# A change to a kernel

A Trainium2 kernel in raw Bass. Each change is traced through the code before it is run; then its result is given, and at the end why.

## The inputs

From the reference program:

~~~python
D_MODEL = 1024
BATCH = 1
SEQ = 256
DEPTH = 2
N_ATTN = (DEPTH + 1) // 2
N_LRU = DEPTH // 2
N_DENSE = (DEPTH + 1) // 2
N_MOE = DEPTH // 2
N_HEADS = 8
HEAD_DIM = D_MODEL // N_HEADS // 2
V_DIM = 2 * HEAD_DIM
Q_BLOCK = 128
SCALE = HEAD_DIM ** -0.5
NEG_INF = -1e30
NUM_BUCKETS = 32
MAX_EXACT = NUM_BUCKETS // 2
MAX_DISTANCE = 128
D_RNN = 1280
N_LRU_BLOCKS = 10
LRU_BLOCK = D_RNN // N_LRU_BLOCKS
CONV_WIDTH = 4
LRU_C = 8.0
D_FF = 2816
N_EXPERTS = 8
TOP_K = 2
D_FF_EXPERT = 3584
NORM_EPS = 1e-6
SUBLN_EPS = 1e-5
kernel_name = "hybrid_diffattn_rglru_moe"
~~~

The reference program's inputs, by name, type and shape:

~~~text
x: float32 [1, 256, 1024]
norm_mix: float32 [2, 1024]
norm_ffn: float32 [2, 1024]
norm_final: float32 [1024]
rel_bias: float32 [32, 8]
attn_w_qkv: float32 [1, 1024, 3072]
attn_w_o: float32 [1, 1024, 1024]
attn_lambda_q1: float32 [1, 64]
attn_lambda_k1: float32 [1, 64]
attn_lambda_q2: float32 [1, 64]
attn_lambda_k2: float32 [1, 64]
attn_subln: float32 [1, 128]
lru_w_in: float32 [1, 1024, 2560]
lru_conv_w: float32 [1, 4, 1280]
lru_conv_b: float32 [1, 1280]
lru_gate_a_w: float32 [1, 10, 128, 128]
lru_gate_a_b: float32 [1, 1280]
lru_gate_x_w: float32 [1, 10, 128, 128]
lru_gate_x_b: float32 [1, 1280]
lru_lambda: float32 [1, 1280]
lru_w_out: float32 [1, 1280, 1024]
ffn_w_gate: float32 [1, 1024, 2816]
ffn_w_up: float32 [1, 1024, 2816]
ffn_w_down: float32 [1, 2816, 1024]
moe_router: float32 [1, 1024, 8]
moe_w_gate: float32 [1, 8, 1024, 3584]
moe_w_up: float32 [1, 8, 1024, 3584]
moe_w_down: float32 [1, 8, 3584, 1024]
~~~

## The kernel

This version passes the check below. Parts that the changes do not touch are left out, as marked.

~~~python
import math
from contextlib import ExitStack
import numpy as np
import concourse.bass as bass
from concourse import mybir
F32 = mybir.dt.float32
F32R = mybir.dt.float32r
BF16 = mybir.dt.bfloat16
I32 = mybir.dt.int32
ALU = mybir.AluOpType
ACT = mybir.ActivationFunctionType
AX_X = mybir.AxisListType.X
P = 128
# ... lines 14 to 19 left out
def build_trunk(nc, x, norm_mix, norm_ffn, norm_final, rel_bias, w_qkv, w_o, lq1, lk1, lq2, lk2, subln,
                w_in, conv_w, conv_b, ga_w, ga_b, gx_w, gx_b, lam_p, w_out,
                f_gate, f_up, f_down, router, m_gate, m_up, m_down, out):
    _, S, D = x.shape
    NB = S // P
# ... lines 25 to 32 left out
    RB = R // P
    FF = f_gate.shape[2]
    E = m_gate.shape[1]
# ... lines 36 to 39 left out
    EC = len(WIDTHS)
    FC = FF // CW
    XP = 3
# ... lines 43 to 83 left out
    COUNT = [w // 256 for w in WIDTHS]
# ... lines 85 to 127 left out
    x_rows = nc.dram_tensor("x_rows", [S + P, D], F32).ap()
    with ExitStack() as ctx:
        def sb(name, shape, dt=F32):
            return ctx.enter_context(nc.sbuf_tensor(name, shape, dt))
        def sem(name):
            return ctx.enter_context(nc.semaphore(name))
# ... lines 134 to 136 left out
        xres = sb("xres", [P, NB, D])
        hn = sb("hn", [P, NB, D])
        gain = sb("gain", [P, D])
# ... lines 140 to 142 left out
        work = sb("work", [P, 10760])
        ident = sb("ident", [P, P])
# ... lines 145 to 148 left out
        small = sb("small", [P, 466])
        neg_lam = small[:, 0:1]
        ss = small[:, 2:4]
        rstd = small[:, 4:6]
        nt = small[:, 6:8]
        lam_e = small[:, 10:12]
        ntmp = small[:, 12:14]
        sd = small[:, 8:10]
# ... lines 157 to 164 left out
        warm = small[:, 370:375]
# ... lines 166 to 182 left out
        ss4 = small[:, 426:430].rearrange("p (b h) -> p b h", b=NB)
# ... lines 184 to 187 left out
        slot_cur = small[:, 382:384]
# ... lines 189 to 191 left out
        add_rows = small[:, 387:388].bitcast(I32)
# ... lines 193 to 213 left out
        wga = work[:, 7680:8960].rearrange("p (n e) -> p n e", n=RB)
        wgx = work[:, 8960:10240].rearrange("p (n e) -> p n e", n=RB)
        hs = work[:, 7680:10240].rearrange("p (n t) -> p n t", n=RB)
        xb = work[:, 10240:10240 + 2 * 259].rearrange("p (n t) -> p n t", n=2)
        xc = hn[:, 0, :].rearrange("p (j n t) -> p j n t", j=2, n=2)
        ig = hn[:, 1, 512:1024].rearrange("p (n t) -> p n t", n=2)
        root_row = hn[:, 1, 0:S]
        yT_hi = split[:, 0:2560].rearrange("p (n t) -> p n t", n=RB)
        yT_lo = split[:, 2560:5120].rearrange("p (n t) -> p n t", n=RB)
        act_e = work[:, 0:WIDE]
        xtf = work[:, 0:2048] .rearrange("p (c t) -> p c t", c=KC)
        rt_b = [work[:, 2048 + 16 * k:2064 + 16 * k].rearrange("p (b e) -> p b e", b=NB) for k in range(12)]
        H_PARTS = ((0, slice(0, 1024)), (1, slice(0, 512)), (1, slice(512, 1024)))
        y_hi = split[:, 4096:5120]
        y_lo = split[:, 5120:6144]
        onehot = split[:, 6144:6400].rearrange("p (b s) -> p b s", b=NB)
        onehotT = split[:, 6400:6656]
        eT_hi = [split[:, 2048 * k:2048 * k + 1024].rearrange("p (s t) -> p s t", s=8) for k in range(2)]
        eT_lo = [split[:, 2048 * k + 1024:2048 * k + 2048].rearrange("p (s t) -> p s t", s=8) for k in range(2)]
        fetched = work[:, 8704:9728]
        row_squares = work[:, 8704:9728]
        pair = work[:, 2240:2368].rearrange("p (b e f) -> p b e f", b=NB, e=E)
        above = work[:, 2368:2496].rearrange("p (b e f) -> p b e f", b=NB, e=E)
        bound = work[:, 2496:2560].rearrange("p (e f) -> p e f", e=E)
# ... lines 238 to 243 stand in the diff
            return x_ring[:, s, :] if s < XR else w_ring[:, s - XR, :]
        def head_cols(w, m):
            return w.rearrange("p (c n) -> p c n", c=KC)[:, :, P * m:P * m + P]
        sel16 = sb("sel16", [P, NB, E], BF16)
        ps = ctx.enter_context(nc.psum_tensor("ps", [P, 8, 512], F32))
        GB, UB, TB, D0 = 0, 2, 4, 6
# ... lines 250 to 260 left out
        in_small, in_gain, in_lru, in_rel, rel_out = (sem("in_small"), sem("in_gain"),
# ... lines 262 to 264 left out
        x_ready, sq_ready, var_ready, root_ready, hn_ready = (sem("x_ready"), sem("sq_ready"), sem("var_ready"),
                                                              sem("root_ready"), sem("hn_ready"))
# ... lines 267 to 276 left out
        cur_ok = sem("cur_ok")
# ... lines 278 to 284 left out
        oh_ok, oht_ps, oht_ok = sem("oh_ok"), sem("oht_ps"), sem("oht_ok")
        gat_ps, gat_hi, gat_lo = sem("gat_ps"), sem("gat_hi"), sem("gat_lo")
        es_ok, ea_ok, et_ps, eh_ok, el_ok = sem("es_ok"), sem("ea_ok"), sem("et_ps"), sem("eh_ok"), sem("el_ok")
        ys_hi, ys_lo, sc_ps, sc_ok, out_done = sem("ys_hi"), sem("ys_lo"), sem("sc_ps"), sem("sc_ok"), sem("out_done")
        member_ok, slot_ps, slot_ok, ys_ok = sem("member_ok"), sem("slot_ps"), sem("slot_ok"), sem("ys_ok")
        slot_link, col_ok, y_done = sem("slot_link"), sem("col_ok"), sem("y_done")
# ... lines 291 to 296 stand in the diff
        sroot_ps, sroot_ok = sem("sroot_ps"), sem("sroot_ok")
        root_ps, gate_raw, ixs_ok = sem("root_ps"), sem("gate_raw"), sem("ixs_ok")
        in_w0, w0_hi, w0_lo, rel_scaled = sem("in_w0"), sem("w0_hi"), sem("w0_lo"), sem("rel_scaled")
        in_g, g_ps, gcol_ok, rw_ok = sem("in_g"), sem("g_ps"), sem("gcol_ok"), sem("rw_ok")
        sum_ps, rstd_ok, hcol_lo = sem("sum_ps"), sem("rstd_ok"), sem("hcol_lo")
        INIT = 32
        block = ctx.enter_context(nc.Block())
        @block.sync
        def _(sp):
            for b in range(NB):
                sp.dma_start(xres[:, b, :], x[0, b * P:(b + 1) * P, :]).then_inc(in_x[b], 16)
            def load(n, src, uses=0):
                if n >= WR:
                    sp.wait_ge(lo_ready, uses * PASS + (n - land_back(n) + 1))
                dst = land(n)[:, 0:src.shape[1] * src.shape[2]]
                sp.dma_start(dst.rearrange("p (c n) -> p c n", c=src.shape[1]), src).then_inc(landed[land_slot(n)], 16)
            for part in range(2):
                sp.dma_start(land(0)[:, 1024 * part:1024 * part + 1024].rearrange("p (c n) -> p c n", c=4),
# ... lines 315 to 317 left out
            for n in range(WR, P_MOE):
                if n == P_IN - 3:
                    sp.wait_ge(on_ready, 4)
                    sp.dma_start(gain[:, :], norm_ffn[1:2, :].to_broadcast([P, D])).then_inc(in_gain, 16)
                    sp.dma_start(wga, ga_w[0].rearrange("n d e -> d n e")).then_inc(in_lru, 16)
                    sp.dma_start(wgx, gx_w[0].rearrange("n d e -> d n e")).then_inc(in_lru, 16)
                load(n, static[n])
            sp.wait_ge(y_ok, 4)
# ... lines 326 to 333 stand in the diff
                with nc.sync.Fori(E, total) as p:
                    e = nc.sync.value_load(small[0:1, bass.ds(p + (312 - E), 1)].bitcast(I32), min_val=0,
# ... lines 336 to 348 stand in the diff
            nc.gpsimd.memset(tri[:, :], 0.0).then_inc(pool_link, 1)
            pool.wait_ge(pool_link, 2)
            nc.gpsimd.affine_select(out=ident[:, :], in_=ident[:, :], compare_op=ALU.not_equal, fill=1.0,
                                    base=0, pattern=[[-1, P]], channel_multiplier=1).then_inc(consts, 1)
            with nc.allow_non_contiguous_dma(reason="small parameters"):
# ... lines 354 to 363 left out
                buckets = [bucket_of(n, BUCKETS, BUCKETS // 2, 128) for n in range(S)]
                single = BUCKETS // 2
                nc.gpsimd.tensor_copy(rel_row[:, P - 1:P - 1 + single], relT[:, 0:single])
                for k in range(single, BUCKETS):
                    n0, n1 = P - 1 + buckets.index(k), P - 1 + S - buckets[::-1].index(k)
                    ins = nc.gpsimd.tensor_copy(rel_row[:, n0:n1], relT[:, k:k + 1].to_broadcast([HEADS, n1 - n0]))
# ... lines 370 to 372 left out
                for k, a in enumerate((lq1, lk1, lq2, lk2)):
                    pool.dma_start(lamv[:, k, :], a[0:1, :].to_broadcast([P, HD])).then_inc(in_small, 16)
                pool.dma_start(rw[:, :, :], router[0].rearrange("(c p) e -> p c e", p=P)).then_inc(in_small, 16)
            pool.wait_ge(rel_out, 16)
            skew = bass.AP(rel_scratch.tensor, 0, [[1, P], [3 * P, HEADS], [1, S]])
# ... lines 378 to 384 left out
                           allow_small_or_imprecise_dtypes=True).then_inc(late_consts, 1)
            for b in range(NB):
                nc.gpsimd.iota(member[:, b, 0:1], pattern=[[1, 1]], base=1 + P * b, channel_multiplier=1,
# ... lines 388 to 393 stand in the diff
            pool.wait_ge(ix_ok, RB // 2)
            pool.wait_ge(sqt_ok, 2)
            nc.gpsimd.tensor_tensor(ix[:, RB // 2:RB, :], ix[:, RB // 2:RB, :], hs[:, RB // 2:RB, :],
                                    ALU.mult).then_inc(ixs_ok, 1)
            pool.wait_ge(in_gain, 16)
            for k, (b, o) in enumerate(H_PARTS):
                pool.wait_ge(x_ready, 10 + k)
                nc.gpsimd.tensor_tensor(hn[:, b, o], xres[:, b, o], gain[:, o], ALU.mult).then_inc(xg_ok, 1)
            pool.dma_start(x_rows[0:S, :].rearrange("(b p) n -> p b n", p=P), xres[:, :, :]).then_inc(rows_in_x, 16)
            pool.dma_start(x_rows[S:S + P, :], xres[:, 0, :]).then_inc(rows_in_x, 16)
# ... lines 404 to 409 stand in the diff
                nc.gpsimd.indirect_dma_start(out=fetched, out_offset=None, in_=h_rows[:, :],
                                             in_offset=bass.IndirectOffsetOnAxis(ap=fetch_rows, axis=0),
                                             ).then_inc(rows_in_h, 16)
            def add_back(p):
                pool.wait_ge(ys_ok, p)
                pool.wait_ge(cur_ok, p)
                pool.wait_ge(rows_in_x, p * 16 + (INIT - 16))
                nc.gpsimd.sem_inc(pool_go, 1)
                nc.gpsimd.indirect_dma_start(out=x_rows[:, :],
                                             out_offset=bass.IndirectOffsetOnAxis(ap=add_rows, axis=0),
                                             in_=y_rows, in_offset=None, compute_op=ALU.add).then_inc(rows_in_x, 16)
            pool.wait_ge(rows_in_h, INIT)
            fetch(0)
            pool.wait_ge(route_ok, 1)
            pool.wait_ge(last_ok, 1)
            last = nc.gpsimd.value_load(last_pass.bitcast(I32), min_val=E - 1, max_val=E + XP - 1)
            with nc.gpsimd.Fori(1, last) as p:
# ... lines 427 to 437 stand in the diff
            done = [0]
            def copy(out, in_):
                return nc.scalar.activation(out, in_, ACT.Copy)
# ... lines 441 to 448 left out
            def square_sums(t):
                if t:
                    nc.scalar.activation(warm[:, t:t + 1], nt[:, 0:1], ACT.Sqrt)
                else:
                    act.wait_ge(consts, 1)
                    nc.scalar.activation(warm[:, 0:1], ident[:, 0:1], ACT.Sqrt)
                for b in range(NB):
                    square_sum(t, b)
            def square_sum(t, b):
# ... lines 458 to 461 left out
                if (t, b) == (3, 1):
                    act.wait_ge(sq_ready, 2 * t + 1)
                nc.scalar.activation(row_squares if t == 3 else hn[:, b, :], xres[:, b, :], ACT.Square,
                                     accum_out=ss[:, b:b + 1]).then_inc(sq_ready, 1)
            def xt_gain(g, chunks, banks, count):
                for c in chunks:
                    act.wait_ge(xt_ps, count + c + 1)
                    o = 256 * (c // len(banks))
                    nc.scalar.activation(xt_hi[:, c, :], ps[:, banks[c % len(banks)], o:o + 256], ACT.Copy,
                                         scale=gcol[:, g + c:g + c + 1]).then_inc(xt_hi_ok, 1)
            def root(t):
                act.wait_ge(var_ready, t + 1)
                nc.scalar.activation(sd, nt, ACT.Sqrt).then_inc(root_ready, 1)
            def xt_sub(count, banks, c0):
                for j, b in enumerate(banks):
                    act.wait_ge(xt_ps, count + j + 1)
                    nc.scalar.activation(xt_hi[:, c0 + 2 * j:c0 + 2 * j + 2, :].rearrange("p c t -> p (c t)"), ps[:, b, :],
                                         ACT.Copy, scale=sub_col).then_inc(xt_hi_ok, 1)
            def exps(h):
                act.wait_ge(masked, 4 * (h + 1))
                for c in range(2):
                    for b in range(2):
                        seg = ex[:, h % 2, c, 256 * (1 - b):256 + 128 * (1 - b)]
                        k = 2 * c + b
                        nc.scalar.activation(seg, seg, ACT.Exp, bias=mx[:, h % 2, k:k + 1], scale=-1.0,
                                             accum_out=es[:, h % 2, k:k + 1]).then_inc(exp_done, 1)
# ... lines 488 to 490 left out
            def o_square(j):
                act.wait_ge(o_done, 2 * j + 2)
                nc.scalar.activation(o_sq[:, 4 * (j % 2):4 * (j % 2) + 4, :].rearrange("p n e -> p (n e)"),
                                     ps[:, O_BANKS[j], :], ACT.Square).then_inc(osq_ok, 1)
# ... lines 495 to 501 left out
            def head_root(k):
                act.wait_ge(ovar, k + 1)
                nc.scalar.activation(oss[:, 1, 8 * k:8 * k + 8], oss[:, 0, 8 * k:8 * k + 8],
                                     ACT.Sqrt).then_inc(oroot, 1)
# ... lines 506 to 546 left out
            nc.scalar.activation(lt[:, 1, :], lt[:, 0, :], ACT.Exp, scale=-1.0).then_inc(de_ok, 1)
# ... lines 548 to 586 left out
            for i in range(FC + 1):
                last = i == FC
# ... lines 589 to 596 left out
                for b in range(NB):
                    cols = 256 if last else CW
                    nc.scalar.activation(act_f[:, b, 0:cols], ps[:, b, 0:cols], ACT.Silu,
                                         scale=rstd[:, b:b + 1]).then_inc(fs, 1)
# ... lines 601 to 611 left out
            def recurrence_gates(j):
# ... lines 613 to 625 left out
                for m in range(2):
                    b = 2 * j + m
                    nc.scalar.activation(rt[:, b, :], ra[:, b, :], ACT.Tanh,
                                         scale=decay[:, b:b + 1]).then_inc(t_ok, 1)
# ... lines 630 to 636 left out
            for g in range(2):
                n0, n1 = g * RB // 2, (g + 1) * RB // 2
                nc.scalar.activation(hs[:, n0:n1, :], rt[:, n0:n1, :], ACT.Sqrt, scale=-1.0).then_inc(sqt_ok, 1)
            hi_upto(P_IN + RB - 1)
            for b in range(RB):
                nc.scalar.activation(ra[:, b, :], ra[:, b, :], ACT.Exp, scale=decay2[:, b:b + 1]).then_inc(a_ok, 1)
# ... lines 643 to 670 left out
            copy(xtf[:, 0:4, P:S], ps[:, 6, :].rearrange("p (c t) -> p c t", c=4)).then_inc(xtf_a, 1)
            act.wait_ge(xt_ps, 31)
            copy(xtf[:, 4:6, P:S], ps[:, 7, 0:256].rearrange("p (c t) -> p c t", c=2)).then_inc(xtf_a, 1)
# ... lines 674 to 684 left out
            def full_row(b):
                act.wait_ge(gat_ps, 4)
                nc.scalar.activation(hn[:, b, :], hn[:, b, :], ACT.Copy, scale=rstd[:, b:b + 1]).then_inc(hn_ready, 1)
            def expert(p, final=False):
# ... lines 689 to 698 left out
                def eT_split_hi(i):
                    act.wait_ge(et_ps, p * EC + (i + 1))
                    n = WIDTHS[i] // P
                    copy(eT_hi[i % 2][:, 0:n, :].rearrange("p s t -> p (s t)"),
                         ps[:, TB:TB + n // 4, :].rearrange("p a n -> p (a n)")).then_inc(eh_ok, 1)
                def silu(i):
# ... lines 705 to 710 left out
                    nc.scalar.activation(act_e[:, 0:n], ps[:, GB:GB + n // 512, :].rearrange("p a n -> p (a n)"),
                                         ACT.Silu, scale=slot_root if isinstance(p, int) else 1.0).then_inc(es_ok, 1)
                hi_run(0, 3)
                if not isinstance(p, int):
                    act.wait_ge(piece_used, p * PASS + P_MOE)
                    act.wait_ge(cur_ok, p)
                    act.wait_ge(rows_in_x, p * 16 + (INIT - 16))
                    nc.scalar.activation(y_rows, ps[:, D0:D0 + 2, :].rearrange("p a n -> p (a n)"), ACT.Copy,
                                         scale=slot_cur[:, 1:2]).then_inc(ys_ok, 1)
# ... lines 720 to 725 left out
                hi_run(8, 11)
                silu(1)
                hi_run(12, 12)
# ... lines 729 to 734 stand in the diff
                silu(3)
                eT_split_hi(2)
                hi_run(34, 34)
# ... lines 738 to 740 left out
                if not final:
# ... lines 742 to 747 left out
            act.wait_ge(route_ok, 1)
            act.wait_ge(last_ok, 1)
            last = nc.scalar.value_load(last_pass.bitcast(I32), min_val=E - 1, max_val=E + XP - 1)
            with nc.scalar.Fori(1, last) as p:
# ... lines 752 to 783 stand in the diff
            done = [0]
            V = nc.vector
            def link(ins):
# ... lines 787 to 789 left out
            def lo_upto(n):
                while done[0] <= n:
                    k = done[0]
                    dve.wait_ge(hi_ready, k + 1)
                    V.tensor_tensor(w_lo[:, half_slot(k), :], land(k), w_hi[:, half_slot(k), :].bitcast(F32),
                                    ALU.subtract).then_inc(lo_ready, 1)
                    done[0] += 1
            def rsqrt(out, var, root_of, tmp, last=None):
                link(V.reciprocal(out, root_of))
                link(V.scalar_tensor_tensor(tmp, out, -0.5, out, ALU.mult, ALU.mult))
                link(V.tensor_tensor(tmp, tmp, var, ALU.mult))
                if last is None:
                    link(V.scalar_tensor_tensor(out, tmp, 1.5, out, ALU.add, ALU.mult))
                else:
                    V.scalar_tensor_tensor(out, tmp, 1.5, out, ALU.add, ALU.mult).then_inc(rstd_ok, 1)
                    dve.wait_ge(rstd_ok, last)
            def variance(t):
                dve.wait_ge(sq_ready, 2 * t + 2)
                V.tensor_scalar(nt, ss, 1.0 / D, 1e-6, ALU.mult, ALU.add).then_inc(var_ready, 1)
            def inverse_root(t):
                dve.wait_ge(var_ready, t + 1)
                dve.wait_ge(root_ready, t + 1)
                rsqrt(rstd, nt, sd, ntmp, t + 1)
            def norm(t, gains):
                variance(t)
                inverse_root(t)
                dve.wait_ge(in_gain, 16 * gains)
                for b in range(NB):
                    V.scalar_tensor_tensor(hn[:, b, :], xres[:, b, :], rstd[:, b:b + 1], gain[:, :],
                                           ALU.mult, ALU.mult).then_inc(hn_ready, 1)
            def xt_gain(g, chunks, banks, count):
                for c in chunks:
                    dve.wait_ge(xt_hi_ok, count + c + 1)
                    o = 256 * (c // len(banks))
                    V.scalar_tensor_tensor(xt_lo[:, c, :], ps[:, banks[c % len(banks)], o:o + 256],
                                           gcol[:, g + c:g + c + 1], xt_hi[:, c, :].bitcast(F32),
                                           ALU.mult, ALU.subtract).then_inc(xt_lo_ok, 1)
            def xt_sub(count, banks, c0):
                for j, b in enumerate(banks):
                    dve.wait_ge(xt_hi_ok, count + j + 1)
                    chunks = slice(c0 + 2 * j, c0 + 2 * j + 2)
                    V.scalar_tensor_tensor(xt_lo[:, chunks, :].rearrange("p c t -> p (c t)"), ps[:, b, :], sub_col,
                                           xt_hi[:, chunks, :].rearrange("p c t -> p (c t)").bitcast(F32),
                                           ALU.mult, ALU.subtract).then_inc(xt_lo_ok, 1)
            def mask(h):
# ... lines 835 to 839 left out
                for c in range(2):
                    for b in range(2):
                        n0, n1 = 256 * (1 - b), 256 + 128 * (1 - b)
                        k = 2 * c + b
                        V.tensor_tensor_reduce(out=ex[:, h % 2, c, n0:n1], in0=ps[:, 4 + c, n0:n1],
                                               in1=bias[:, h, P * (b + 1) - 1::-1], scale=-SCALE, scalar=3e38, op0=ALU.add,
                                               op1=ALU.min, accum_out=mx[:, h % 2, k:k + 1]).then_inc(masked, 1)
            def mix(h):
# ... lines 848 to 852 left out
                V.scalar_tensor_tensor(e[:, 0, 256:384], e[:, 1, 256:384], m[:, 0:1], e[:, 0, 256:384],
                                       ALU.mult, ALU.add).then_inc(probs, 1)
# ... lines 855 to 860 left out
            def head_norm(k):
# ... lines 862 to 871 left out
                V.tensor_scalar(st(0), st(0), 1e-5, None, ALU.add).then_inc(ovar, 1)
# ... lines 873 to 880 left out
            def add_to_x(bank, b, half):
                xs = xres[:, b, 512 * half:512 * half + 512]
                V.tensor_tensor(xs, xs, ps[:, bank, :], ALU.add).then_inc(x_ready, 1)
            def second_lo(m):
                dve.wait_ge(hi_ready if m else w1_hi, 1 + m)
                V.tensor_tensor(head_cols(w_lo[:, half_slot(1), :], m), head_cols(land(1), m),
                                head_cols(w_hi[:, half_slot(1), :].bitcast(F32), m),
                                ALU.subtract).then_inc(lo_ready if m else w1_lo, 1)
            def first_lo(part):
                o = slice(1024 * part, 1024 * part + 1024)
                dve.wait_ge(hi_ready if part else w0_hi, 1)
                V.tensor_tensor(w_lo[:, half_slot(0), o], land(0)[:, o], w_hi[:, half_slot(0), o].bitcast(F32),
                                ALU.subtract).then_inc(lo_ready if part else w0_lo, 1)
# ... lines 894 to 896 left out
            dve.wait_ge(sq_ready, 2)
            V.tensor_scalar(nt, ss, 1.0 / D, 1e-6, ALU.mult, ALU.add).then_inc(var_ready, 1)
            dve.wait_ge(var_ready, 1)
            dve.wait_ge(root_ready, 1)
            rsqrt(rstd, nt, sd, ntmp, 1)
            V.tensor_scalar(hn[:, 0, :], xres[:, 0, :], rstd[:, 0:1], None, ALU.mult).then_inc(hn_ready, 1)
            V.tensor_scalar(hn[:, 1, :], xres[:, 1, :], rstd[:, 1:2], None, ALU.mult).then_inc(hn_b1, 1)
# ... lines 904 to 999 left out
            for i in range(FC + 1):
                last = i == FC
# ... lines 1002 to 1171 left out
            for j, b in enumerate((M0, M1)):
                dve.wait_ge(gat_hi, j + 1)
                V.tensor_tensor(xt_lo[:, 4 * j:4 * j + 4, 0:P], ps[:, b, :].rearrange("p (c t) -> p c t", c=4),
                                xt_hi[:, 4 * j:4 * j + 4, 0:P].bitcast(F32), ALU.subtract).then_inc(gat_lo, 1)
# ... lines 1176 to 1178 left out
            V.tensor_copy(slot_root, ps[:, D0 + 1, 0:1]).then_inc(sroot_ok, 1)
# ... lines 1180 to 1183 left out
            V.tensor_tensor(diff, diff, rstd.unsqueeze(2), ALU.mult).then_inc(gexp_in, 1)
# ... lines 1185 to 1195 left out
            def pass_count():
                link(V.tensor_tensor_scan(ranks, rt_b[9][:, 0, :], counts, 0.0, ALU.mult, ALU.add))
                V.tensor_scalar(last_pass.bitcast(I32), ranks[0:1, E - 1:E], float(E - 1), None, ALU.add).then_inc(last_ok, 1)
# ... lines 1199 to 1214 left out
            def expert(p, final=False):
                first = isinstance(p, int)
                def lo(j):
# ... lines 1218 to 1221 left out
                    V.tensor_tensor(w_lo[:, half_slot(n), :], land(n), w_hi[:, half_slot(n), :].bitcast(F32),
                                    ALU.subtract).then_inc(lo_ready, 1)
# ... lines 1224 to 1226 left out
                def eT_split_lo(i):
                    dve.wait_ge(eh_ok, p * EC + (i + 1))
                    n = WIDTHS[i] // P
                    V.tensor_tensor(eT_lo[i % 2][:, 0:n, :].rearrange("p s t -> p (s t)"),
                                    ps[:, TB:TB + n // 4, :].rearrange("p a n -> p (a n)"),
                                    eT_hi[i % 2][:, 0:n, :].rearrange("p s t -> p (s t)").bitcast(F32),
                                    ALU.subtract).then_inc(el_ok, 1)
# ... lines 1234 to 1243 left out
                def slots_in(bank, count):
# ... lines 1245 to 1247 left out
                    V.scalar_tensor_tensor(slot_next[:, 0:1], ps[:, bank, 0:1], -1.0, spare, ALU.add,
                                           ALU.add).then_inc(slot_link, 1)
# ... lines 1250 to 1258 left out
                if first:
                    slots_in(D0, p + 1)
                lo_run(9, 9)
                if not first:
                    dve.wait_ge(ys_ok, p)
                    dve.wait_ge(rows_in_x, p * 16 + INIT)
                V.tensor_copy(slot_cur, slot_next)
                V.tensor_copy(add_rows, slot_next[:, 0:1]).then_inc(cur_ok, 1)
                if not final:
                    V.tensor_copy(member[:, :, 1:2], combs[:, :, bass.ds(p + 1, 1)]).then_inc(member_ok, 1)
                    V.tensor_copy(g_cur.unsqueeze(2), slots[:, :, bass.ds(p + 1, 1)]).then_inc(col_ok, 1)
                    dve.wait_ge(col_ok, p + 1)
                    for b in range(NB):
                        V.tensor_scalar(onehot[:, b, :], iota_s[:, :], g_cur[:, b:b + 1], None,
                                        ALU.is_equal).then_inc(oh_ok, 1)
                lo_run(10, 12)
                eT_split_lo(0)
# ... lines 1276 to 1285 stand in the diff
                lo_run(18, 19)
                if first:
                    further_pass(0)
# ... lines 1289 to 1305 left out
                if not final:
                    for j, b in enumerate((GB + 1, UB + 1)):
                        dve.wait_ge(gat_hi, p * 2 + (2 + j + 1))
                        V.tensor_tensor(xt_lo[:, 4 * j:4 * j + 4, 0:P], ps[:, b, :].rearrange("p (c t) -> p c t", c=4),
                                        xt_hi[:, 4 * j:4 * j + 4, 0:P].bitcast(F32), ALU.subtract).then_inc(gat_lo, 1)
# ... lines 1311 to 1313 left out
            dve.wait_ge(last_ok, 1)
            last = V.value_load(last_pass.bitcast(I32), min_val=E - 1, max_val=E + XP - 1)
            with V.Fori(1, last) as p:
# ... lines 1317 to 1342 stand in the diff
            def mm3(acc, xh, xl, wh, wl, start, stop, weights_stay=False):
                terms = ((xh, wh), (xl, wh), (xh, wl))
                for k, (a, b) in enumerate(terms):
                    stationary, moving = (b, a) if weights_stay else (a, b)
                    ins = T.matmul(acc, stationary, moving, start=start and k == 0, stop=stop and k == 2)
# ... lines 1348 to 1382 left out
            def down_bank(n, bank, k, ah, al, subs, last):
# ... lines 1384 to 1388 left out
                ins.then_inc(piece_used if last else sum_ps, 1)
# ... lines 1390 to 1407 left out
            def keep_warm(bank, n):
                for _ in range(n):
                    T.matmul(ps[:, bank, :], xt_hi[:, 0, 0:P], xt_hi[:, 0:2, :], start=True, stop=True)
# ... lines 1411 to 1427 left out
            def values(h):
# ... lines 1429 to 1433 left out
                T.matmul(ps[:, bank, o + P:o + 2 * P], a[:, 128:256], v[:, 1, e], start=False, stop=True).then_inc(o_done, 1)
# ... lines 1435 to 1438 left out
            T.transpose(ps[:, 6, 0:4 * KC + 1], g_rows, ident[0:4 * KC + 1, 0:4 * KC + 1]).then_inc(g_ps, 1)
            for _ in range(8):
                T.matmul(ps[:, 0, 0:P], ident[:, :], ident[:, :], start=True, stop=True)
            for b in range(NB):
                pe.wait_ge(hn_b1 if b else hn_ready, 1)
# ... lines 1444 to 1552 left out
            for i in range(FC + 1):
                last = i == FC
# ... lines 1555 to 1599 left out
            pe.wait_ge(rstd_ok, 3)
# ... lines 1601 to 1644 left out
            last = (RB - 2, RB - 1)
# ... lines 1646 to 1660 left out
            down_bank(P_MOE - 1, 5, 3, yT_hi, yT_lo, last, True)
# ... lines 1662 to 1665 left out
            keep_warm(1, 2)
# ... lines 1667 to 1669 left out
            keep_warm(0, 6)
            pe.wait_ge(late_consts, 7)
            pe.wait_ge(sel_ok, 1)
            T.matmul(ps[:, POS, 0:E], tri[:, :], sel16[:, 0, :], start=True, stop=True)
            T.matmul(ps[:, POS, E:2 * E], ones[:, :], sel16[:, 0, :], start=True, stop=False)
            T.matmul(ps[:, POS, E:2 * E], tri[:, :], sel16[:, 1, :], start=False, stop=True)
            T.matmul(ps[:, POS, 2 * E:3 * E], ones[:, :], sel16[:, 0, :], start=True, stop=False)
            T.matmul(ps[:, POS, 2 * E:3 * E], ones[:, :], sel16[:, 1, :], start=False, stop=True).then_inc(pos_ps, 1)
            keep_warm(0, 3)
            def gather(bank, j):
                for m in range(4):
                    c = 4 * j + m
                    for b in range(NB):
# ... lines 1683 to 1695 stand in the diff
                                   start=b == 0, stop=b == NB - 1)
                ins.then_inc(slot_ps, 1)
            pe.wait_ge(xg_ok, 3)
# ... lines 1699 to 1702 left out
            def expert(p, final=False):
# ... lines 1704 to 1747 left out
                def down_last(q, half):
# ... lines 1749 to 1751 left out
                    last = q == COUNT[EC - 1] - 1
# ... lines 1753 to 1755 left out
                    if last:
                        ins.then_inc(y_done, 1)
                def turn_e(i):
                    pe.wait_ge(ea_ok, p * EC + (i + 1))
                    for m in range(WIDTHS[i] // P):
                        ins = T.transpose(ps[:, TB + m // 4, P * (m % 4):P * (m % 4) + P], act_e[:, P * m:P * m + P],
                                          ident[:, :])
# ... lines 1763 to 1766 left out
                if first:
                    pe.wait_ge(rstd_ok, 4)
                    for b in range(NB):
                        ins = T.matmul(ps[:, D0 + 1, 0:1], onehot[:, b, :].bitcast(F32), rstd[:, b:b + 1],
# ... lines 1771 to 1775 left out
                if first:
                    pe.wait_ge(member_ok, 1)
                    slot_tokens(D0)
                turn_e(0)
                columns("up", 1, UB)
                pe.wait_ge(el_ok, p * EC + 1)
                if first:
                    pe.wait_ge(slot_link, 3)
# ... lines 1784 to 1802 stand in the diff
                pe.wait_ge(el_ok, p * EC + 2)
                down_e(1, 0, COUNT[1])
                pe.wait_ge(es_ok, p * EC + 3)
# ... lines 1806 to 1810 left out
                turn_e(3)
                if final:
                    down_e(2, 2, COUNT[2])
# ... lines 1814 to 1820 stand in the diff
                for j, bank in enumerate((GB + 1, UB + 1)):
                    for m in range(4):
                        c = 4 * j + m
                        ins = T.transpose(ps[:, bank, P * m:P * m + P], fetched[:, P * c:P * c + P], ident[:, :])
# ... lines 1825 to 1828 left out
            expert(0)
            pe.wait_ge(route_ok, 1)
            pe.wait_ge(last_ok, 1)
            last = T.value_load(last_pass.bitcast(I32), min_val=E - 1, max_val=E + XP - 1)
# ... lines 1833 to 1840 stand in the diff
        "ffn_w_up", "ffn_w_down", "moe_router", "moe_w_gate", "moe_w_up", "moe_w_down"]
def kernel(**inputs):
    import numpy as _np
    import concourse.bacc as _bacc
# ... lines 1845 to 1856 left out
~~~

## The check

Each version is built for the chip and then run in the instruction-level simulator with its race detector on. The run must end, and the outputs must be finite and agree with the reference within bounds. A version can fail by a data race, a semaphore race, a deadlock, NaN or inf, wrong values, a read of memory that it has not written, or a refusal by the build. The simulator fills memory that was never written with NaN and refuses most reads of bytes that still belong to an earlier tile.

## Change 1, to the kernel above

~~~diff
--- before.py
+++ after.py
@@ -238,6 +238,8 @@
         slot_root = small[:, 388:389]
         squares = work[:, 0:2048].rearrange("p (b n) -> p b n", b=NB)
         y_rows = work[:, 9728:10752]
+        z_rows = work[:, 8704:9728]
+        power = small[:, 464:466]
         x_ring = work[:, 2560:2560 + XR * PIECE].rearrange("p (k n) -> p k n", k=XR)
         def land(n):
             s = land_slot(n)
@@ -291,6 +293,8 @@
         last_ok = sem("last_ok")
         rows_in_h, rows_in_x, x_back = sem("rows_in_h"), sem("rows_in_x"), sem("x_back")
         pool_go = sem("pool_go")
+        row_link, rows_ok, rows_out, rows_slot = sem("row_link"), sem("rows_ok"), sem("rows_out"), sem("rows_slot")
+        z_ok, in_final = sem("z_ok"), sem("in_final")
         xg_ok, out_ok = sem("xg_ok"), sem("out_ok")
         hn_b1 = sem("hn_b1")
         w1_hi, w1_lo = sem("w1_hi"), sem("w1_lo")
@@ -326,8 +330,6 @@
             with nc.sync.Fori(0, E) as p:
                 for j, src in enumerate(expert_pieces(p)):
                     load(P_MOE + j, src, uses=p)
-            sp.wait_ge(hn_ready, 3)
-            sp.dma_start(gain[:, :], norm_final.rearrange("(a n) -> a n", a=1).to_broadcast([P, D])).then_inc(in_gain, 16)
             sp.wait_ge(route_ok, 1)
             total = nc.sync.value_load(passes.bitcast(I32), min_val=E, max_val=E + XP)
             with nc.sync.If(total > E):
@@ -336,13 +338,11 @@
                                            max_val=E - 1)
                     for j, src in enumerate(expert_pieces(e)):
                         load(P_MOE + j, src, uses=p)
-            sp.wait_ge(rows_in_x, total * 16 + (INIT - 16))
-            sp.dma_start(xres[:, :, :], x_rows[0:S, :].rearrange("(b p) n -> p b n", p=P)).then_inc(x_back, 16)
-            for half in range(2):
-                o = slice(512 * half, 512 * half + 512)
-                sp.wait_ge(hn_ready, 4 + half)
-                sp.dma_start(out[0, P:S, o], hn[:, 1, o]).then_inc(out_done, 16)
-            sp.wait_ge(out_done, 16 * 2 * NB)
+            for b in range(NB):
+                sp.wait_ge(rows_ok, b + 1)
+                sp.dma_start(out[0, P * b:P * b + P, :], hn[:, b, :]).then_inc(rows_out, 16)
+            sp.wait_ge(rows_out, 16 * NB)
+            sp.wait_ge(out_done, 16)
         @block.gpsimd
         def _(pool):
             nc.gpsimd.memset(ident[:, :], 0.0).then_inc(pool_link, 1)
@@ -388,6 +388,7 @@
                                allow_small_or_imprecise_dtypes=True).then_inc(late_consts, 1)
             nc.gpsimd.iota(spare_row, pattern=[[1, 1]], base=1 + S, channel_multiplier=1,
                            allow_small_or_imprecise_dtypes=True).then_inc(late_consts, 1)
+            nc.gpsimd.memset(power, -0.5).then_inc(row_link, 1)
             for j in range(RB // 2):
                 pool.wait_ge(ri_ok, 2 * j + 2)
                 nc.gpsimd.tensor_tensor(ix[:, 2 * j:2 * j + 2, :], ig, xc[:, j % 2], ALU.mult).then_inc(ix_ok, 1)
@@ -404,6 +405,7 @@
             pool.wait_ge(hn_ready, 3)
             pool.dma_start(h_rows[0:S, :].rearrange("(b p) n -> p b n", p=P), hn[:, :, :]).then_inc(rows_in_h, 16)
             pool.dma_start(h_rows[S:S + P, :], hn[:, 0, :]).then_inc(rows_in_h, 16)
+            pool.dma_start(gain[:, :], norm_final.rearrange("(a n) -> a n", a=1).to_broadcast([P, D])).then_inc(in_final, 16)
             def fetch(p):
                 pool.wait_ge(slot_ok, p + 2)
                 nc.gpsimd.sem_inc(pool_go, 1)
@@ -427,11 +429,30 @@
                 add_back(p)
                 fetch(p)
             add_back(last)
-            pool.wait_ge(in_gain, 32)
-            for half in range(2):
-                o = slice(512 * half, 512 * half + 512)
-                pool.wait_ge(sc_ok, 1 + 2 * half)
-                nc.gpsimd.tensor_tensor(hn[:, 0, o], xres[:, 0, o], gain[:, o], ALU.mult).then_inc(xg_ok, 1)
+            pool.wait_ge(cur_ok, last + 1)
+            pool.wait_ge(rows_in_x, last * 16 + INIT)
+            nc.gpsimd.sem_inc(pool_go, 1)
+            nc.gpsimd.indirect_dma_start(out=y_rows, out_offset=None, in_=x_rows[:, :],
+                                         in_offset=bass.IndirectOffsetOnAxis(ap=add_rows, axis=0),
+                                         ).then_inc(rows_slot, 16)
+            pool.dma_start(xres[:, :, :], x_rows[0:S, :].rearrange("(b p) n -> p b n", p=P)).then_inc(x_back, 16)
+            pool.wait_ge(sq_ready, 2 * 4 + 2)
+            nc.gpsimd.tensor_scalar(nt, ss, 1.0 / D, 1e-6, ALU.mult, ALU.add).then_inc(row_link, 1)
+            pool.wait_ge(row_link, 2)
+            nc.gpsimd.tensor_tensor(rstd, nt, power, ALU.pow).then_inc(row_link, 1)
+            pool.wait_ge(row_link, 3)
+            pool.wait_ge(in_final, 16)
+            for b in range(NB):
+                nc.gpsimd.tensor_tensor(hn[:, b, :], xres[:, b, :], gain[:, :], ALU.mult).then_inc(row_link, 1)
+                pool.wait_ge(row_link, 4 + b)
+                nc.gpsimd.tensor_scalar(hn[:, b, :], hn[:, b, :], rstd[:, b:b + 1], None, ALU.mult).then_inc(rows_ok, 1)
+            pool.wait_ge(z_ok, 1)
+            nc.gpsimd.tensor_tensor(z_rows[:, 0:512], z_rows[:, 0:512], gain[:, 0:512], ALU.mult).then_inc(xg_ok, 1)
+            pool.wait_ge(rows_out, 16 * NB)
+            pool.wait_ge(out_ok, 2)
+            nc.gpsimd.indirect_dma_start(out=out[0], out_offset=bass.IndirectOffsetOnAxis(ap=add_rows, axis=0),
+                                         in_=z_rows, in_offset=None, bounds_check=S - 1,
+                                         oob_is_err=False).then_inc(out_done, 16)
         @block.scalar
         def _(act):
             links = [0]
@@ -729,6 +750,11 @@
                 eT_split_hi(0)
                 hi_run(13, 21)
                 silu(2)
+                if final:
+                    for b in range(NB):
+                        act.wait_ge(x_back, 16)
+                        nc.scalar.activation(hn[:, b, :], xres[:, b, :], ACT.Square,
+                                             accum_out=ss[:, b:b + 1]).then_inc(sq_ready, 1)
                 hi_run(22, 22)
                 eT_split_hi(1)
                 hi_run(23, 33)
@@ -752,32 +778,16 @@
                 expert(p)
             expert(last, True)
             nc.scalar.activation(warm[:, 4:5], nt[:, 0:1], ACT.Sqrt)
-            act.wait_ge(cur_ok, last + 1)
-            def y_high_rows(half):
-                act.wait_ge(y_done, half + 1)
-                nc.scalar.activation(y_hi[:, 512 * half:512 * half + 512], ps[:, D0 + half, :], ACT.Copy,
-                                     scale=slot_cur[:, 1:2]).then_inc(ys_hi, 1)
-            def out_squares(half, b):
-                o = slice(512 * half, 512 * half + 512)
-                act.wait_ge(sc_ok, NB * half + b + 1)
-                nc.scalar.activation(squares[:, b, o], xres[:, b, o], ACT.Square, scale=D ** -0.5,
-                                     accum_out=ss4[:, b, half:half + 1]).then_inc(sq_ready, 1)
-            y_high_rows(0)
-            out_squares(0, 0)
-            y_high_rows(1)
-            out_squares(0, 1)
-            out_squares(1, 0)
-            out_squares(1, 1)
-            root(4)
-            act.wait_ge(rstd_ok, 5)
             for half in range(2):
                 o = slice(512 * half, 512 * half + 512)
-                act.wait_ge(xg_ok, 4 + half)
-                nc.scalar.activation(hn[:, 0, o], hn[:, 0, o], ACT.Copy, scale=rstd[:, 0:1]).then_inc(out_ok, 1)
-            for half in range(2):
-                o = slice(512 * half, 512 * half + 512)
-                act.wait_ge(out_ok, half + 1)
-                act.dma_start(out[0, 0:P, o], hn[:, 0, o]).then_inc(out_done, 16)
+                act.wait_ge(z_ok, half + 1)
+                nc.scalar.activation(squares[:, 0, o], z_rows[:, o], ACT.Square, scale=D ** -0.5,
+                                     accum_out=ss4[:, 0, half:half + 1]).then_inc(sq_ready, 1)
+            act.wait_ge(var_ready, 5)
+            nc.scalar.activation(sd[:, 0:1], nt[:, 0:1], ACT.Sqrt).then_inc(root_ready, 1)
+            act.wait_ge(rstd_ok, 5)
+            act.wait_ge(xg_ok, 4)
+            nc.scalar.activation(z_rows[:, 0:512], z_rows[:, 0:512], ACT.Copy, scale=rstd[:, 0:1]).then_inc(out_ok, 1)
         @block.vector
         def _(dve):
             links = [0]
@@ -1276,10 +1286,7 @@
                 lo_run(13, 14)
                 gated(1)
                 lo_run(15, 17)
-                if final:
-                    dve.wait_ge(oht_ps, 1)
-                    V.tensor_copy(onehotT, ps[:, TB, 0:S]).then_inc(oht_ok, 1)
-                else:
+                if not final:
                     slots_in(TB, p + 2)
                 if first:
                     pass_count()
@@ -1317,26 +1324,22 @@
                 expert(p)
             expert(last, True)
             dve.wait_ge(cur_ok, last + 1)
+            dve.wait_ge(rows_slot, 16)
             for half in range(2):
                 o = slice(512 * half, 512 * half + 512)
-                dve.wait_ge(ys_hi, half + 1)
-                V.scalar_tensor_tensor(y_lo[:, o], ps[:, D0 + half, :], slot_cur[:, 1:2], y_hi[:, o].bitcast(F32),
-                                       ALU.mult, ALU.subtract).then_inc(ys_lo, 1)
-                if half == 0:
-                    dve.wait_ge(x_back, 16)
-                for b in range(NB):
-                    dve.wait_ge(sc_ps, NB * half + b + 1)
-                    V.tensor_tensor(xres[:, b, o], xres[:, b, o], ps[:, NB * half + b, :], ALU.add).then_inc(sc_ok, 1)
+                dve.wait_ge(y_done, half + 1)
+                V.scalar_tensor_tensor(z_rows[:, o], ps[:, D0 + half, :], slot_cur[:, 1:2], y_rows[:, o],
+                                       ALU.mult, ALU.add).then_inc(z_ok, 1)
             dve.wait_ge(sq_ready, 2 * 4 + 4)
-            V.scalar_tensor_tensor(nt.unsqueeze(2), ss4[:, :, 0:1], 1e-6, ss4[:, :, 1:2], ALU.add,
-                                   ALU.add).then_inc(var_ready, 1)
-            inverse_root(4)
-            dve.wait_ge(in_gain, 32)
-            dve.wait_ge(hn_ready, 3)
-            for half in range(2):
-                o = slice(512 * half, 512 * half + 512)
-                V.scalar_tensor_tensor(hn[:, 1, o], xres[:, 1, o], rstd[:, 1:2], gain[:, o],
-                                       ALU.mult, ALU.mult).then_inc(hn_ready, 1)
+            dve.wait_ge(row_link, 3)
+            dve.wait_ge(rows_ok, NB)
+            V.scalar_tensor_tensor(nt[:, 0:1], ss4[:, 0, 0:1], 1e-6, ss4[:, 0, 1:2], ALU.add, ALU.add).then_inc(var_ready, 1)
+            dve.wait_ge(var_ready, 5)
+            dve.wait_ge(root_ready, 5)
+            rsqrt(rstd[:, 0:1], nt[:, 0:1], sd[:, 0:1], ntmp[:, 0:1], 5)
+            dve.wait_ge(in_final, 16)
+            V.scalar_tensor_tensor(z_rows[:, 512:1024], z_rows[:, 512:1024], rstd[:, 0:1], gain[:, 512:1024],
+                                   ALU.mult, ALU.mult).then_inc(out_ok, 1)
         @block.tensor
         def _(pe):
             T = nc.tensor
@@ -1683,13 +1686,6 @@
                         ins = T.matmul(ps[:, bank, P * m:P * m + P], hn[:, b, P * c:P * c + P],
                                        onehot[:, b, :].bitcast(F32), start=b == 0, stop=b == NB - 1)
                 ins.then_inc(gat_ps, 2)
-            def scatter(half):
-                o = slice(512 * half, 512 * half + 512)
-                pe.wait_ge(ys_lo, half + 1)
-                for b in range(NB):
-                    T.matmul(ps[:, NB * half + b, :], onehotT[:, P * b:P * b + P], y_hi[:, o], start=True, stop=False)
-                    T.matmul(ps[:, NB * half + b, :], onehotT[:, P * b:P * b + P], y_lo[:, o], start=False,
-                             stop=True).then_inc(sc_ps, 1)
             def slot_tokens(bank):
                 for b in range(NB):
                     ins = T.matmul(ps[:, bank, 0:2], onehot[:, b, :].bitcast(F32), member[:, b, :],
@@ -1784,19 +1780,13 @@
                 else:
                     pe.wait_ge(ys_ok, p)
                 down_e(0, 0, COUNT[0])
-                if final:
-                    for b in range(NB):
-                        ins = T.transpose(ps[:, TB, P * b:P * b + P], onehot[:, b, :].bitcast(F32), ident[:, :])
-                    ins.then_inc(oht_ps, 1)
-                else:
+                if not final:
                     pe.wait_ge(member_ok, p + 2)
                     pe.wait_ge(oh_ok, p * 2 + 4)
                     slot_tokens(TB)
                 pe.wait_ge(es_ok, p * EC + 2)
                 columns("gate", 2, GB)
-                if final:
-                    pe.wait_ge(oht_ok, 1)
-                else:
+                if not final:
                     pe.wait_ge(slot_ok, p + 2)
                 turn_e(1)
                 columns("up", 2, UB)
@@ -1814,7 +1804,6 @@
                     pe.wait_ge(el_ok, p * EC + 4)
                     for q, half in ((0, 0), (1, 0), (0, 1), (2, 0), (1, 1), (3, 0), (2, 1)):
                         down_last(q, half)
-                    scatter(0)
                     down_last(3, 1)
                     return
                 pe.wait_ge(rows_in_h, p * 16 + (INIT + 16))
@@ -1833,8 +1822,6 @@
             with T.Fori(1, last) as p:
                 expert(p)
             expert(last, True)
-            keep_warm(TB + 1, 5)
-            scatter(1)
 _INS = ["x", "norm_mix", "norm_ffn", "norm_final", "rel_bias", "attn_w_qkv", "attn_w_o", "attn_lambda_q1",
         "attn_lambda_k1", "attn_lambda_q2", "attn_lambda_k2", "attn_subln", "lru_w_in", "lru_conv_w", "lru_conv_b",
         "lru_gate_a_w", "lru_gate_a_b", "lru_gate_x_w", "lru_gate_x_b", "lru_lambda", "lru_w_out", "ffn_w_gate",
~~~

### Trace

**Step 1. The diff, hunk by hunk.**
- New names: `z_rows = work[:, 8704:9728]`, the same bytes as `fetched` and `row_squares`; `power = small[:, 464:466]`.
- New semaphores: `row_link`, `rows_ok`, `rows_out`, `rows_slot`, `z_ok`, `in_final`.
- SP loses the `norm_final` load into `gain` and the `x_rows` to `xres` load. It now stores `hn` per 128 rows after `rows_ok`, then waits `rows_out` 32 and `out_done` 16.
- Pool gains the memset of `power`, the `gain` load (`in_final`), a gather of `x_rows` into `y_rows`, the `xres` reload, the variance and pow root, two row scalings, an in-place product on `z_rows[:, 0:512]`, and a scatter to `out[0]`.
- ACT gains two squares inside the final expert. Its tail now squares `z_rows`, takes a one-column root and scales the first half.
- DVE loses the `onehotT` copy and the `xres` adds. It forms `z_rows`, redoes the root for column 0 and finishes the second half.
- PE loses `scatter`, the `onehot` transposes and the last `keep_warm`.

**Step 2. Removed waits.** `ys_hi`, `ys_lo`, `sc_ps`, `sc_ok`, `oht_ps` and `oht_ok` lose producers and consumers together in the printed lines: Pool's `sc_ok` wait, ACT's `sc_ok` waits, DVE's `ys_hi`/`sc_ps`/`oht_ps` waits and PE's `oht_ok`/`ys_lo` waits all go. The `in_gain` 32 waits on Pool and DVE go with SP's second load; Pool's `in_gain` 16 still has its producer. No stranded wait shows.

**Step 3. Can the new chain hang?** Take `last = 7`. ACT in `expert(last)` raises `ys_ok` to 7 before the later pieces. Pool's `add_back(7)` waits `ys_ok` 7, `cur_ok` 7 and `rows_in_x` 7*16+16 = 128: two initial stores give 32 and six add-backs give 96. It then brings the count to 144. DVE's wait in `expert(7)` is 7*16+32 = 144, which is met, and `cur_ok` reaches 8. Pool's `cur_ok` 8 and `rows_in_x` 144 pass. The `xres` reload raises `x_back`, which releases ACT's squares. None of these producers depends on ACT passing `x_back`, so no cycle appears.

**Step 4. `sq_ready` counts.** Four earlier norms give 8. The final expert adds two, meeting Pool's `2 * 4 + 2` = 10. The `z_rows` squares add two, meeting DVE's 12. ACT issues them in that order, so the counts agree.

**Step 5. `y_rows` reuse.** The gather overwrites the bytes that `add_back(last)` read. `pool.wait_ge(rows_in_x, last * 16 + INIT)` is full completion of that accumulate, and DVE reads after `rows_slot` 16. Closed. `z_rows` reuses `fetched`: PE's last transposes of `fetched` are in the pass before, and DVE writes only after `y_done`, a later PE increment. Closed as well.

**Step 6. Does anything order Pool's in-place product with ACT's square of the same half?** DVE writes half 0 and raises `z_ok` to 1. ACT then runs:
`act.wait_ge(z_ok, half + 1)`
`nc.scalar.activation(squares[:, 0, o], z_rows[:, o], ACT.Square, ...)`
For half 0 this reads `z_rows[:, 0:512]`, work 8704:9216. Pool runs:
`pool.wait_ge(z_ok, 1)`
`nc.gpsimd.tensor_tensor(z_rows[:, 0:512], z_rows[:, 0:512], gain[:, 0:512], ALU.mult).then_inc(xg_ok, 1)`
It writes the same bytes, and its wait is the same value 1. The Pool waits before it, from the `xres` reload on, are `sq_ready` 10, `row_link` 2 to 5 and `in_final` 16. The half-0 square would be `sq_ready` 11, which Pool never awaits. On the other side, ACT waits `xg_ok` 4 only after both squares and the root, so nothing holds the square until the product is finished or the product until the square is finished.

The Trainium skill's architecture overview states that engines run in parallel and synchronise only through semaphores, and that unsynchronised access to one memory is a hazard. Pool and ACT are two such engines, so this pair is an unordered write against a read. If Pool is still busy with the `hn` rows when `z_ok` arrives, the square may happen to come first in time, yet no semaphore makes it so. If the product lands first, the variance is taken over values already multiplied by the gain.

**Step 7. The other half.** DVE's in-place write of `z_rows[:, 512:1024]` follows its wait `sq_ready` 12, which covers both squares. That half is ordered, which makes the missing wait on Pool's half plain.

**Step 8. `nt`.** Pool writes `nt` after `sq_ready` 10. ACT's squares that raise it stand inside `expert(last, True)`. After that call ACT executes:
`nc.scalar.activation(warm[:, 4:5], nt[:, 0:1], ACT.Sqrt)`
This reads `nt[:, 0:1]`. The write announces itself by `row_link`, a new semaphore that ACT never waits on, and ACT's tail waits come after the read. Pool has no wait on that warm-up either. The warm value is scratch, but this too is an unordered read and write of the same bytes. Unprinted unchanged lines cannot wait on `row_link`, because the name is new. DVE's waits on `row_link` 3 and `rows_ok` 2 come after it has made `z_rows`, and reach ACT only through `var_ready` 5, later than the warm-up.

**Step 9. Remaining places.** `rstd`: Pool writes both columns, reads them for the rows, and DVE rewrites column 0 after `rows_ok` 2; ordered. DVE's `nt[:, 0:1]` write follows `row_link` 3; ordered with Pool's read. `hn`: Pool rewrites it after ACT's squares, through `sq_ready` 10, and SP stores after `rows_ok`. The scatter waits `rows_out` 32, so it overwrites rows that have already landed, and `bounds_check=S - 1` drops the spare indices from S up. `power` occupies the last two columns of `small`; other users of those columns, if any, are in left-out lines. Whether Pool accepts `ALU.pow` in `tensor_tensor` the Trainium skill does not say.

**Step 10. Weighing.** Two unordered pairs stand in the printed code: Pool's `nt` write against ACT's warm-up read, and Pool's product on `z_rows[:, 0:512]` against ACT's square. Both lack an order on every schedule, and the race detector should report one of them before any output is compared. A build refusal of pow or a clash at `power` is only a possibility. The forecast is a data race.

Verdict before the run: it fails with a data race (chance of passing: 4 in 100).

### Result

The version failed with a data race.

~~~text
RaceCondition: Single-core race (core 0)
READ(small) without proper synchronization with prior op WRITE(small) which is Pool instruction #83, but this READ is only synchronized with Pool instructions through #61.
Prior Instruction I-930 :  PL TensorScalarPtr wait:S[sq_ready]>=10 out=[dt.float32@small_set+6:[[466, 128], [1, 2]]] in=[dt.float32@small_set+2:[[466, 128], [1, 2]], 0.0009765625, 0.000001] op0=AluOpType.mult reverse0=False op1=AluOpType.add reverse1=False apply_transpose=False is_tensor_scalar_addr=False is_scalar_tensor_tensor=False is_tensor_tensor_scan=False negate_second_output=False  update:S[row_link]++1
Current Instruction I-2192 : ACT Activation out=[dt.float32@small_set+374:[[466, 128], [1, 1]]] in=[dt.float32@small_set+6:[[466, 128], [1, 1]], 0, 1, 0] func=ActivationFunctionType.Sqrt 
~~~

## Trying a fix

Step 8 found it: Prior I-930 is Pool's `nt` write (columns 6:8 of `small`, `sq_ready` 10, `row_link`); Current I-2192 is ACT's warm-up into column 374, synchronised with Pool only through #61. Read `ident` instead. Step 6's pair on `z_rows[:, 0:512]` needs Pool to await `sq_ready` 11.

~~~diff
--- before.py
+++ after.py
@@ -448,4 +448,5 @@
                 nc.gpsimd.tensor_scalar(hn[:, b, :], hn[:, b, :], rstd[:, b:b + 1], None, ALU.mult).then_inc(rows_ok, 1)
             pool.wait_ge(z_ok, 1)
+            pool.wait_ge(sq_ready, 2 * 4 + 3)
             nc.gpsimd.tensor_tensor(z_rows[:, 0:512], z_rows[:, 0:512], gain[:, 0:512], ALU.mult).then_inc(xg_ok, 1)
             pool.wait_ge(rows_out, 16 * NB)
@@ -778,5 +779,5 @@
                 expert(p)
             expert(last, True)
-            nc.scalar.activation(warm[:, 4:5], nt[:, 0:1], ACT.Sqrt)
+            nc.scalar.activation(warm[:, 4:5], ident[:, 0:1], ACT.Sqrt)
             for half in range(2):
                 o = slice(512 * half, 512 * half + 512)
~~~

ACT already reads `ident` behind `consts`, so its warm-up no longer touches Pool's bytes. The eleventh `sq_ready` is the half-0 square, and the twelfth follows it on ACT. Pool raises `rows_ok` before the new wait, and ACT awaits `xg_ok` 4 only after both squares, so no cycle arises. The remaining risk is a hidden race in the new tail, or wrong values from the two indirect copies. Chance of passing: 82 in 100.

The patched version passed the check.

The pass shows that both edits together close the reported race and leave no fault the check finds; it was not run on a chip. Neither edit was tested alone, so the `sq_ready` 11 wait follows from the code. That wait makes the `z_ok` 1 wait redundant, because ACT waits for `z_ok` 1 before the half-0 square. The bytes of `ident` are Pool's too, but the printed code writes them only at the start, before `consts`; that ACT has passed its wait for `consts` rests on a call in left-out lines. An ACT wait for `row_link` 2 before the warm-up would also order `nt`.

## Why change 1 failed

Engines are ordered only by semaphores, as the Trainium skill's architecture overview states. Before the change DVE wrote `nt` last, after `sq_ready` 12, whose last four increments came from ACT squares issued after the warm-up; the earlier write reached ACT through `var_ready`. On a chip the warm-up's result likely goes unread, while the overlap on `z_rows` could corrupt the variance: a product in place must be ordered after every read that needs the old values.

The trace in hindsight. Step 8 decided the report, and step 6's second pair also holds, though no message named it; likely the first report ended the run.

Recounted, these numbers hold, the first two for `last = 7`: `rows_in_x` 32 + 96 = 128, then 144; `cur_ok` 8; `sq_ready` 8, 10, 11 after the half-0 square, then 12; `rows_out` 32. Step 4's eight early increments rest partly on left-out lines.

The pass of the patched version also settles step 9's doubts about `ALU.pow` and the `power` columns, for the build and the simulator only.

To carry over. When a buffer's writer moves to another engine under a new semaphore, check every remaining reader of it, including warm-up instructions whose result is discarded. When two engines wait for the same semaphore value, check that neither overwrites in place what the other reads, unless a further wait orders the two.
